# A change to a kernel

A Trainium2 kernel in raw Bass. Each change is traced through the code before it is run; then its result is given, and at the end why.

## The inputs

From the reference program:

~~~python
D_MODEL = 1024
BATCH = 1
SEQ = 512
DEPTH = 1
DEC_BATCH = 8
DEC_SEQ = 1
PAST_LEN = 1024
PAGE_SIZE = 128
N_META = 16
N_HEADS = 8
HEAD_DIM = 64
ATTN_WIDTH = N_HEADS * HEAD_DIM
N_IDX_HEADS = 8
IDX_DIM = 64
TOPK_MAX = 256
N_BUCKETS = 32
MAX_DISTANCE = 128
POOL_WINDOWS = (2, 4, 8, 16)
POOL_GROUPS = 4
POOL_WIDTH = D_MODEL // 2
POOL_GROUP_DIM = POOL_WIDTH // POOL_GROUPS
POOL_STATE = 15
N_EXPERTS = 32
TOP_EXPERTS = 4
D_EXPERT = D_MODEL
SWIGLU_LIMIT = 7.0
SWIGLU_ALPHA = 1.702
MOE_BLOCK = 64
Q_BLOCK = 128
EPS = 1e-6
SEG_WIDTHS = (ATTN_WIDTH, ATTN_WIDTH, ATTN_WIDTH, N_IDX_HEADS * IDX_DIM, IDX_DIM, N_IDX_HEADS, POOL_WIDTH, D_MODEL, D_MODEL)
IN_WIDTH = sum(SEG_WIDTHS)
kernel_name = 'dsa_pool_moe_hybrid_step'
_drawn_inputs = setup_inputs
def setup_inputs(seed: int = 0) -> dict:
    key = jax.random.key(seed)
    ks = jax.random.split(key, 24)
    f32 = jnp.float32
    n_pages = PAST_LEN // PAGE_SIZE
    n_used = DEC_BATCH * n_pages
    n_pool = n_used + n_used // 4
    def nrm(k, shape, scale):
        return jax.random.normal(k, shape, f32) * scale
    return {
        'x_prompt': nrm(ks[0], (BATCH, SEQ, D_MODEL), 1.0),
        'x_sample': nrm(ks[1], (DEC_BATCH, DEC_SEQ, D_MODEL), 1.0),
        'cache_k': nrm(ks[2], (DEPTH, n_pool, PAGE_SIZE, N_HEADS, HEAD_DIM), 1.0),
        'cache_v': nrm(ks[3], (DEPTH, n_pool, PAGE_SIZE, N_HEADS, HEAD_DIM), 1.0),
        'cache_kidx': nrm(ks[4], (DEPTH, n_pool, PAGE_SIZE, IDX_DIM), 1.0),
        'state_pool': nrm(ks[5], (DEPTH, DEC_BATCH, POOL_STATE, POOL_WIDTH), 1.0),
        'page_table': jax.random.permutation(ks[6], n_pool)[:n_used].reshape(DEC_BATCH, n_pages).astype(jnp.int32),
        'meta_tokens': nrm(ks[7], (N_META, D_MODEL), 1.0),
        'rel_bias': nrm(ks[8], (N_BUCKETS, N_HEADS), 0.5),
        'g_mix': 1.0 + nrm(ks[9], (DEPTH, D_MODEL), 0.05),
        'w_in': nrm(ks[10], (DEPTH, D_MODEL, IN_WIDTH), D_MODEL ** -0.5),
        'w_pool_mix': nrm(ks[11], (DEPTH, POOL_GROUPS, POOL_GROUP_DIM, POOL_GROUP_DIM), POOL_GROUP_DIM ** -0.5),
        'pool_scale': 1.0 + nrm(ks[12], (DEPTH, POOL_WIDTH), 0.05),
        'w_br_attn': nrm(ks[13], (DEPTH, ATTN_WIDTH, D_MODEL), ATTN_WIDTH ** -0.5),
        'w_br_pool': nrm(ks[14], (DEPTH, POOL_WIDTH, D_MODEL), POOL_WIDTH ** -0.5),
        'w_out': nrm(ks[15], (DEPTH, D_MODEL, D_MODEL), D_MODEL ** -0.5),
        'g_ffn': 1.0 + nrm(ks[16], (DEPTH, D_MODEL), 0.05),
        'w_router': nrm(ks[17], (DEPTH, D_MODEL, N_EXPERTS), D_MODEL ** -0.5),
        'b_router': nrm(ks[18], (DEPTH, N_EXPERTS), 0.01),
        'w_gate_up': nrm(ks[19], (DEPTH, N_EXPERTS, D_MODEL, 2 * D_EXPERT), D_MODEL ** -0.5),
        'b_gate_up': nrm(ks[20], (DEPTH, N_EXPERTS, 2 * D_EXPERT), 0.01),
        'w_down': nrm(ks[21], (DEPTH, N_EXPERTS, D_EXPERT, D_MODEL), D_EXPERT ** -0.5),
        'b_down': nrm(ks[22], (DEPTH, N_EXPERTS, D_MODEL), 0.01),
        'g_final': 1.0 + nrm(ks[23], (D_MODEL,), 0.05),
    }
def setup_inputs(seed=0):
    import zlib
    import numpy as np
    out = dict(_drawn_inputs(seed))
    spreads = {}
    factors = {'b_gate_up': 8.0, 'b_down': 8.0}
    for name, (base, spread) in spreads.items():
        noise = np.random.default_rng([zlib.crc32(name.encode()), seed]).standard_normal(out[name].shape)
        drawn = base * np.exp(spread * noise) if base else spread * noise
        out[name] = jnp.asarray(drawn.astype(out[name].dtype))
    for name, factor in factors.items():
        out[name] = (out[name] * factor).astype(out[name].dtype)
    return out
~~~

## The kernel

This version passes the check below. Parts that the changes do not touch are left out, as marked.

~~~python
from contextlib import ExitStack
import concourse.bass as bass
import numpy as np
from concourse import mybir
F32 = mybir.dt.float32
F32R = mybir.dt.float32r
I32 = mybir.dt.int32
U32 = mybir.dt.uint32
ALU = mybir.AluOpType
ACT = mybir.ActivationFunctionType
AX = mybir.AxisListType
POOL = mybir.EngineType.Pool
SP = mybir.EngineType.SP
P = 128
D = 1024
KD = D // P
META, SEQ, NS = 16, 512, 8
NP_ = META + SEQ
NT = NP_ + NS
HALF = NT // 2
NTILE = 5
TAIL = NT - 4 * P
H, HD = 8, 64
# ... lines 24 to 42 left out
RING = 4096
KEYS = [min(P * (t + 1), NP_) for t in range(NTILE)]
ROWS = [P, P, P, P, META]
# ... lines 46 to 50 left out
def build_step(nc, xT, xnat, consts, g_mix, w_mt, w_wi, w_v, w_mix, pool_scale, w_bra, w_brp, w_out,
# ... lines 52 to 55 left out
    with ctx:
        def sb(name, shape, dt=F32):
            return ctx.enter_context(nc.sbuf_tensor(name, shape, dt))
        def sem(name):
            return ctx.enter_context(nc.semaphore(name))
# ... lines 61 to 65 left out
        W6 = sb("weight_ring", [P, 6 * RING])
# ... lines 67 to 86 left out
        with ExitStack() as early:
            HR, QK, QI, VN = [early.enter_context(nc.sbuf_tensor(name, [P, n], F32)) for name, n in
# ... lines 89 to 94 left out
        def part(region, at, *shape):
            n = int(np.prod(shape))
            v = region[:, at:at + n]
            names = "abcd"[:len(shape)]
            if len(shape) == 1:
                return v
            return v.rearrange(f"p ({' '.join(names)}) -> p {' '.join(names)}", **dict(zip(names[1:], shape[1:])))
        def slot(n):
            return n * RING
        ident = cst[:, C_ID:C_ID + P]
# ... lines 105 to 113 left out
        head8 = cst[:, C_H8:C_H8 + H]
        wsel = cst[0:64, C_WSEL:C_WSEL + NS]
        valid = cst[:, C_VALID:C_VALID + 1]
        x_in = part(X1, 0, KD, NT)
        sq = part(X2, 0, KD, NT)
# ... lines 119 to 125 stand in the diff
        wring = part(WR, 0, 4, 1024)
        w_v_sb = part(W6, slot(5), KD, AW)
        kv = [part(W6, slot(n), NPAGE, AW) for n in range(2)]
        pT = part(W6, slot(2), PG, PAD + NT)
        pool_a = part(W6, slot(2) + 2208, PAD + NT)
        pool_b = part(W6, slot(2) + 2760, PAD + NT)
        mix_sb = part(W6, slot(2) + 3312, PG, P)
        wi_sb = part(W6, slot(2) + 3824, KD, H)
        vexp = part(W6, slot(2) + 2208, 2, AW)
        pt = [part(W6, slot(2) + 512 * n, 512) for n in range(4)]
        causal0 = part(W6, slot(2) + 2048, P)
        strip = part(W6, slot(3), H, STRIP)
        score = part(W6, slot(3) + H * STRIP, SCORE_W)
        score_s = part(W6, slot(3) + H * STRIP + SCORE_W, KEYS_S)
        zi = part(W6, slot(3) + H * STRIP + SCORE_W + 1032, 320)
        lg = [part(W6, slot(5) + 528 * n, 528) for n in range(4)]
        mb = [part(W6, slot(2) + 3232, 528), part(W6, slot(5) + 2112, 528)]
        lg_s = part(W6, slot(5), 2, 257)
        ptz = part(W6, slot(5) + 514, 16, P)
        om = part(W6, slot(5) + 2562, 2, AW)
        bias_sb = part(W6, slot(3) + H * STRIP + SCORE_W + 1032, 256)
        kidx = part(HR, 0, 4, KEYS_S)
        relu_p = [part(X2, 528 * n, 528) for n in range(2)]
        relu_s = part(X2, 1056, KEYS_S)
        stT = part(X2, 2112, PG * NS, 15)
        zq = part(X2, 2592, 1040)
# ... lines 152 to 158 stand in the diff
        def hf(t):
            return part(X2, D * t, D) if t < 4 else part(VN, D, D)
        zrow = part(VN, 2 * D, 512)
        hfT = [part(QI, n * 1024, KD, P) for n in range(2)]
# ... lines 163 to 198 left out
        esum = small(109, 40)
        rsum = small(149, 40)
# ... lines 201 to 210 left out
        PS = ctx.enter_context(nc.psum_tensor("PS", [P, 8, 512], F32))
        PSF = PS[:, :, :].rearrange("p a b -> p (a b)")
        def bank(n, w=512, at=0):
            return PSF[:, 512 * n + at:512 * n + at + w]
# ... lines 215 to 233 stand in the diff
        S = {n: sem(n) for n in names}
        w_full = [sem(f"w_full{n}") for n in range(4)]
        kv_full = [sem(f"kv_full{n}") for n in range(2)]
        r_full = [sem(f"ring_full{n}") for n in range(6)]
# ... lines 238 to 241 left out
        J_SS, J_QI, J_KI, J_WI, J_K, J_Q, J_P, J_V, J_MIX, J_GATE = 0, 1, 5, 6, 7, 11, 15, 19, 24, 28
# ... lines 243 to 246 left out
        def job_of(n):
            if n < 5:
                return J_QI + n
            if n < N_MT:
                return J_K + n - 5
            return J_GATE + n - N_MT if n < N_MT + 3 * KD else J_A + n - N_MT - 3 * KD
        DOTS = [(t, h) for t in (4, 3, 2, 1) for h in range(H)]
        HEADS = [(t, h) for t in range(NTILE) for h in range(H)]
        def link(eng, ins, name, count):
            count[0] += 1
            ins.then_inc(S[name], 1)
            eng.wait_ge(S[name], count[0])
        block = ctx.enter_context(nc.Block())
        @block.sync
        def _(sp):
            def item(n):
                if n >= 4:
                    sp.wait_ge(S["proj_done"], job_of(n - 4) + 1)
# ... lines 265 to 299 left out
            sp.wait_ge(S["dots_ready"], len(DOTS))
            sp.wait_ge(S["zi_set"], 16 * 16)
            sp.dma_start(o_state, state[:, 1:, :]).then_inc(S["out_done"], 16)
# ... lines 303 to 308 left out
            sp.wait_ge(S["dots_ready"], len(DOTS) + 1)
# ... lines 310 to 314 left out
            sp.wait_ge(S["act_taken"], J_V + NTILE)
            sp.dma_start(o_kT, kT).then_inc(S["out_done"], 16)
            sp.dma_start(o_kiT, kiT[0:64, :]).then_inc(S["out_done"], 16)
            sp.wait_ge(S["pool_done"], PG)
            sp.dma_start(o_v[0:4 * P].rearrange("(t p) x -> p t x", p=P), vN[:, 0:4, :]).then_inc(S["out_done"], 16)
            sp.dma_start(o_v[4 * P:NT], vN[0:TAIL, 4, :]).then_inc(S["vtail_out"], 16)
            sp.wait_ge(S["vtail_out"], 16)
            for b in range(NS):
                sp.dma_start(vexp[8 * (b % 4):8 * (b % 4) + 8, b // 4, :], o_v[NP_ + b].partition_broadcast(8)).then_inc(S["vnew_in"], 16)
# ... lines 324 to 328 left out
            def ring_load(c, e):
                if c < CHUNKS:
                    src = w_gu[bass.ds(e, 1), c].rearrange("a p x -> (a p) x")
                else:
                    src = w_down[bass.ds(e, 1), c - CHUNKS].rearrange("a p x -> (a p) x")
                sp.dma_start(W6[:, slot(c):slot(c + 1)], src).then_inc(r_full[c], 16)
# ... lines 335 to 341 stand in the diff
                sp.dma_start(xn(t)[0:TROWS[t]], xnat[t * P:t * P + TROWS[t]]).then_inc(S["xn_in"], 16)
            for c in range(2, 6):
                ring_load(c, 0)
            sp.dma_start(b_gu_sb, b_gu).then_inc(S["bgu_in"], 16)
            sp.wait_ge(S["proj_done"], J_A + KD)
# ... lines 347 to 349 left out
            for t in range(NTILE):
                sp.wait_ge(S["dve_taken"], KD + t + 1)
                sp.dma_start(y_acc[t * P:t * P + TROWS[t]], xn(t)[0:TROWS[t]]).then_inc(S["acc_init"], 16)
                sp.wait_ge(S["hf_done"], t + 1)
                sp.dma_start(h_rows[t * P:t * P + TROWS[t]], hf(t)[0:TROWS[t]]).then_inc(S["acc_init"], 16)
            for c in range(2):
                ring_load(c, 0)
            sp.wait_ge(S["acc_init"], 16 * 2 * NTILE)
# ... lines 358 to 373 left out
            sp.wait_ge(S["all_added"], 1)
            for t in range(NTILE):
                sp.dma_start(yf[0:TROWS[t], t, :], y_acc[t * P:t * P + TROWS[t]]).then_inc(yf_full[t], 16)
            for t in range(NTILE):
                sp.wait_ge(S["fin_y"], t + 1)
                sp.dma_start(o_y[t * P:t * P + TROWS[t]], yf[0:TROWS[t], t, :]).then_inc(S["out_done"], 16)
            sp.wait_ge(S["out_done"], 16 * (4 + NTILE))
        @block.gpsimd
        def _(po):
            n = [0]
            po.wait_ge(S["cst_in"], 16)
            po.memset(ones[:, :], 1.0).then_inc(S["ones_set"], 1)
            po.memset(eps_t, EPS).then_inc(S["eps_set"], 1)
            po.wait_ge(S["ones_set"], 1)
            po.wait_ge(S["eps_set"], 1)
            link(po, po.memset(zi, 0.0), "po_step", n)
# ... lines 390 to 396 left out
            po.wait_ge(S["act_taken"], J_QI + 4)
            ziv = zi.rearrange("p (j x) -> p j x", x=80)
            for r in range(2):
# ... lines 400 to 406 stand in the diff
                po.wait_ge(S["kinew_set"], r + 1)
            po.wait_ge(S["act_taken"], J_WI + 1)
            po.dma_start(wi_row, wi_nat[META:META + NS, 4, :]).then_inc(S["wi_out"], 16)
# ... lines 410 to 412 left out
            po.tensor_scalar(wblk[0:64], wsel, wcol[0:64], None, ALU.mult).then_inc(S["wblk_done"], 1)
# ... lines 414 to 418 left out
            for i, t in enumerate((4, 3, 2, 1)):
                po.wait_ge(S["acc_done"], H * (i + 1))
                v = score[0:ROWS[t], SCORE_AT[t] + P * t:SCORE_AT[t] + KEYS[t]]
                po.affine_select(out=v, in_=v, compare_op=ALU.is_ge, fill=NONCAUSAL, base=0,
                                 pattern=[[-1, ROWS[t]]], channel_multiplier=1).then_inc(S["causal_done"], 1)
                po.wait_ge(S["causal_done"], i + 1)
            po.wait_ge(S["pool_pad"], 1)
            po.wait_ge(S["stT_in"], 16)
            for g in range(PG):
                w = 2 << g
                po.wait_ge(S["act_taken"], J_P + g + 1)
                src = pT[:, g, :]
                for s in range(g + 1):
                    dst = pool_a if s % 2 == 0 else pool_b
                    link(po, po.tensor_tensor(dst[:, PAD:PAD + NP_], src[:, PAD:PAD + NP_],
                                              src[:, PAD - (1 << s):PAD + NP_ - (1 << s)], ALU.add), "po_step", n)
                    src = dst
                sd = src[:, PAD + NP_:PAD + NT]
                st = stT[:, NS * g:NS * g + NS, :]
                link(po, po.tensor_tensor(sd, pT[:, g, PAD + NP_:PAD + NT], st[:, :, 14], ALU.add), "po_step", n)
                for k in range(2, w):
                    link(po, po.tensor_tensor(sd, sd, st[:, :, 15 - k], ALU.add), "po_step", n)
                link(po, po.tensor_tensor(src[:, PAD:2 * PAD], src[:, PAD:2 * PAD], rcnt[:, g, :], ALU.mult), "po_step", n)
                link(po, po.tensor_scalar(src[:, 2 * PAD:], src[:, 2 * PAD:], 1.0 / w, None, ALU.mult), "po_step", n)
                po.dma_start(o_pT[:, g, :], pT[:, g, PAD + NP_ - 15:PAD + NT]).then_inc(S["ztmp_in"], 16)
                po.wait_ge(S["ztmp_in"], 16 * (g + 1))
                po.tensor_tensor(pT[:, g, PAD:], src[:, PAD:], pT[:, g, PAD:], ALU.subtract).then_inc(S["pool_done"], 1)
                po.wait_ge(S["pool_done"], g + 1)
            po.wait_ge(S["act_taken"], J_V + NTILE)
# ... lines 448 to 457 stand in the diff
                po.wait_ge(S["b_mult"], d + 1)
            po.wait_ge(S["act_taken"], J_A)
            link(po, po.memset(causal0, 0.0), "po_step", n)
            link(po, po.affine_select(out=causal0, in_=causal0, compare_op=ALU.is_ge, fill=OUT, base=0,
                                      pattern=[[-1, P]], channel_multiplier=1), "po_step", n)
            po.wait_ge(S["strip_in"], 16)
            for i, (t, h) in enumerate(HEADS):
                if i == 1:
                    po.wait_ge(S["attn_s_done"], 2)
                if h == 0 and t:
                    po.wait_ge(S["mask_done"], t)
                if i >= 2:
                    po.wait_ge(S["lgp_done"], i - 1)
                r, w = ROWS[t], KEYS[t]
                m = causal0 if t == 0 else score[:, SCORE_AT[t]:SCORE_AT[t] + w]
                po.tensor_tensor(mb[i % 2][0:r, 0:w], m[0:r], strip[0:r, h, 512 - P * t:512 - P * t + w], ALU.add)\
                    .then_inc(S["mb_done"], 1)
                po.wait_ge(S["mb_done"], i + 1)
            po.wait_ge(S["m_done"], KD)
            link(po, po.memset(zrow[0:CAP], 0.0), "po_step", n)
            for a in range(2):
                po.dma_start(y_acc[NT:NT + CAP, 512 * a:512 * a + 512], zrow[0:CAP]).then_inc(scat[a], 16)
                po.wait_ge(scat[a], 16)
                po.dma_start(h_rows[NT:NT + CAP, 512 * a:512 * a + 512], zrow[0:CAP]).then_inc(S["zero_rows"], 16)
            po.wait_ge(S["zero_rows"], 32)
            po.wait_ge(S["acc_init"], 16 * 2 * NTILE)
            def gather(b, e, u):
                po.wait_ge(S["idx_ready"], b * SELS + e + 1)
                po.sem_inc(S["pool_may"], 1)
                po.indirect_dma_start(xg[u][0:CAP], None, h_rows, bass.IndirectOffsetOnAxis(ap=idx_i[u][0:CAP, :], axis=0))\
                    .then_inc(gath[u], 16)
            def experts(b):
                gather(b, 0, 0)
                with po.Fori(0, NE // 2) as i:
                    for u in range(2):
# ... lines 493 to 499 left out
                        po.sem_inc(S["pool_may"], 1)
# ... lines 501 to 510 left out
            po.memset(spare, 0.0).then_inc(S["all_added"], 1)
        @block.scalar
        def _(act):
            def take(j, dst, src, func=ACT.Copy, scale=1.0):
                act.wait_ge(S["proj_done"], j + 1)
                return nc.scalar.activation(dst, src, func, scale=scale)
            def wide(j):
                return PB[j % 2][:, :, 0:HALF]
            def halves(ap):
                return ap.rearrange("p (a b) -> p a b", a=2)
            for k in range(KD):
                if k % 2 == 0:
                    act.wait_ge(x_full[k // 2], 16)
                act.activation(sq[:, k, :], x_in[:, k, :], ACT.Square).then_inc(S["sq_done"], 1)
            act.wait_ge(S["eps_set"], 1)
# ... lines 526 to 533 stand in the diff
            nc.scalar.activation(wi_nat[:, 0:4, :], PB[J_WI % 2][:, 0, 0:32].rearrange("p (t h) -> p t h", h=H), ACT.Copy)
            nc.scalar.activation(wi_nat[0:TAIL, 4, :], PB[J_WI % 2][0:TAIL, 0, 32:40], ACT.Copy).then_inc(S["act_taken"], 1)
            for i, (t, h) in enumerate(DOTS):
# ... lines 537 to 543 stand in the diff
            act.wait_ge(S["dots_ready"], len(DOTS) + 1)
            act.activation(relu_s[0:64], PSF[0:64, 4 * 512:4 * 512 + KEYS_S], ACT.Relu).then_inc(S["relu_done"], 1)
            for c in range(4):
                take(J_Q + c, halves(qT[:, c, :]), wide(J_Q + c), scale=HD ** -0.5).then_inc(S["act_taken"], 1)
            act.wait_ge(S["act_taken"], J_Q + 4)
            act.wait_ge(S["zq_zero"], 1)
            for hp in range(2):
# ... lines 551 to 559 stand in the diff
            for t in range(NTILE):
                r = TROWS[t]
                take(J_V + t, vN[0:r, t, :], PB[(J_V + t) % 2][0:r, 0, :]).then_inc(S["act_taken"], 1)
            for g in range(PG):
                act.wait_ge(S["small_in"], 96)
                take(J_MIX + g, halves(pT[:, g, PAD:]), wide(J_MIX + g), scale=psc_sb[:, g:g + 1]).then_inc(S["act_taken"], 1)
            act.wait_ge(S["acc_done"], len(DOTS))
            act.wait_ge(S["sidx_taken"], 1)
            act.wait_ge(S["pool_done"], PG)
            for d in range(KD):
                j = J_GATE + 3 * d
                take(j, halves(sbb[:, d, :]), wide(j), ACT.Sigmoid).then_inc(S["act_taken"], 1)
                if d == 0:
                    act.wait_ge(S["out_done"], 16 * 4)
                else:
                    act.wait_ge(S["b_mult"], d)
                act.wait_ge(S["proj_done"], j + 2)
                nc.scalar.activation(halves(btmp), wide(j + 1), ACT.Copy).then_inc(S["act_taken"], 1)
                take(j + 2, halves(sga[:, d, :]), wide(j + 2), ACT.Sigmoid).then_inc(S["act_taken"], 1)
                if d == 0:
                    act.wait_ge(S["nmax_s"], 1)
# ... lines 581 to 583 left out
            def pt_out(i):
                t = HEADS[i][0]
                act.wait_ge(S["pt_ready"], i + 1)
                if i >= 4:
                    act.wait_ge(S["pv_pair"], i // 2 - 1)
                r, nk = ROWS[t], -(-KEYS[t] // P)
                if t < 4:
                    act.activation(pt[i % 4][:, 0:nk * r], PTB[i % 2][:, 0:nk * r], ACT.Copy).then_inc(S["pt_taken"], 1)
                else:
                    act.activation(pt[i % 4][:, 0:4 * r], PTB[i % 2][:, 0:4 * r], ACT.Copy)
                    act.activation(pt[i % 4][0:META, 4 * r:5 * r], PTB[i % 2][0:META, 4 * r:5 * r], ACT.Copy).then_inc(S["pt_taken"], 1)
            def ao_out(t):
                act.wait_ge(S["pv_pair"], 4 * t + 4)
                r = ROWS[t]
                act.activation(attnT[:, :, P * t:P * t + r], AO[t % 2][:, 0:4 * r].rearrange("p (c r) -> p c r", c=4), ACT.Copy)\
                    .then_inc(S["ao_taken"], 1)
            for i, (t, h) in enumerate(HEADS):
                r, w = ROWS[t], KEYS[t]
                act.wait_ge(S["lgp_done"], i + 1)
                act.activation(lg[i % 4][0:r, 0:w], lg[i % 4][0:r, 0:w], ACT.Exp, bias=nmax[0:r, i:i + 1], scale=-1.0,
                               accum_out=esum[0:r, i:i + 1]).then_inc(S["exp_done"], 1)
                if i >= 2:
                    pt_out(i - 2)
                if h == 3 and t:
                    ao_out(t - 1)
            pt_out(len(HEADS) - 2)
            pt_out(len(HEADS) - 1)
            ao_out(NTILE - 1)
            def hfT_out(t):
                r = TROWS[t]
                act.wait_ge(S["hfT_ready"], t + 1)
                if t >= 2:
                    act.wait_ge(S["router_ready"], t - 1)
                act.activation(hfT[t % 2][:, :, 0:r], PSF[:, 3072:3072 + KD * r].rearrange("p (k r) -> p k r", k=KD),
                               ACT.Copy).then_inc(S["hfT_taken"], 1)
            for t in range(NTILE):
# ... lines 620 to 622 left out
                act.activation(hf(t)[0:r], xn(t)[0:r], ACT.Square, accum_out=rms[0:r, t:t + 1]).then_inc(S["row_ms"], 1)
                act.wait_ge(S["row_ms"], 2 * t + 1)
                act.activation(rms[0:r, t:t + 1], rms[0:r, t:t + 1], ACT.Sqrt, bias=eps_t[0:r], scale=1.0 / D).then_inc(S["row_ms"], 1)
# ... lines 626 to 628 left out
            act.wait_ge(S["sel_ready"], 1)
            act.activation(rt_w, rt_w, ACT.Exp).then_inc(S["sel_ready"], 1)
            def hTe_out(n):
                act.wait_ge(S["xt_ready"], n)
                act.activation(hTe.rearrange("p (a k) s -> p a (k s)", a=2), PS[:, 2:4, 0:4 * CAP], ACT.Copy).then_inc(S["hTe_ready"], 1)
            def high(ne, f):
                act.wait_ge(r_full[CHUNKS + f // 4], (ne + 1) * 16)
                act.wait_ge(S["part_used"], ne * KD + f + 1)
                act.activation(w_hi[:, f % 4, :], W6[:, slot(4) + D * f:slot(4) + D * f + D], ACT.Copy).then_inc(S["w_high"], 1)
            def experts(b):
                hTe_out(b * SELS + 1)
                with act.Fori(0, NE // 2) as i:
                    for u in range(2):
                        e = i * 2 + u
                        for c in range(CHUNKS):
                            act.wait_ge(S["clamp_done"], (b * NE + e) * CHUNKS + c + 1)
                            act.activation(sg_t[c % 2], gu_t[c % 2][:, 0:2, :], ACT.Sigmoid, scale=1.702).then_inc(S["sig_done"], 1)
# ... lines 646 to 651 left out
                        act.activation(ysc[u][0:CAP], PSF[0:CAP, 4 * 512:6 * 512], ACT.Copy, scale=gcol[u][0:CAP]).then_inc(S["y_ready"], 1)
            act.wait_ge(S["cnt_ready"], 1)
            act.sem_inc(S["y_ready"], 1)
# ... lines 655 to 666 left out
        def _(pe):
            used = [0]
            def free(j):
                if j < 2:
                    return
                if j - 2 < J_A:
                    pe.wait_ge(S["act_taken"], j - 1)
                else:
                    pe.wait_ge(S["dve_taken"], j - 1 - J_A)
            def project(j, lhs, rhs, nk, item=True, rows=P):
# ... lines 677 to 684 left out
                mm.then_inc(S["proj_done"], 1)
# ... lines 686 to 690 left out
            pe.wait_ge(S["ones_set"], 1)
# ... lines 692 to 697 left out
            mm.then_inc(S["proj_done"], 1)
            pe.wait_ge(w_full[0], 16)
            for k in range(KD):
                pe.wait_ge(S["h_done"], k + 1)
                for a in range(2):
                    mm = pe.matmul(PB[J_QI % 2][:, a, 0:HALF], w(k), hk(k)[:, HALF * a:HALF * a + HALF], start=(k == 0), stop=(k == KD - 1))
            mm.then_inc(S["proj_done"], 1)
            used[0] = 1
            for c in range(1, 4):
                project(J_QI + c, w, hk, KD)
            project(J_KI, w, hk, KD)
            free(J_WI)
            pe.wait_ge(S["small_in"], 96)
            for t in range(NTILE):
                for k in range(KD):
                    mm = pe.matmul(PB[J_WI % 2][0:TROWS[t], 0, H * t:H * t + H], hT[:, k, P * t:P * t + TROWS[t]], wi_sb[:, k, :],
# ... lines 714 to 731 stand in the diff
            for a in range(3):
                lo, hi = 512 * a, min(KEYS_S, 512 * a + 512)
                for j in range(4):
                    mm = pe.matmul(PSF[0:64, 4 * 512 + lo:4 * 512 + hi], zi[:, 64 * j:64 * j + 64], kidx[:, j, lo:hi],
                                   start=(j == 0), stop=(j == 3))
            mm.then_inc(S["dots_ready"], 1)
            project(J_Q, w, hk, KD)
            pe.wait_ge(S["relu_done"], len(DOTS) + 1)
            pe.wait_ge(S["wblk_done"], 1)
            for a in range(3):
                lo, hi = 512 * a, min(KEYS_S, 512 * a + 512)
                mm = pe.matmul(PSF[0:NS, 4 * 512 + lo:4 * 512 + hi], wblk[0:64], relu_s[0:64, lo:hi], start=True, stop=True)
            mm.then_inc(S["dots_ready"], 1)
            for c in range(1, 4):
                project(J_Q + c, w, hk, KD)
            def qk_sample(b):
                g, m = divmod(b, 4)
                if b == 0:
                    pe.wait_ge(S["zq_done"], 4)
                    pe.wait_ge(S["sidx_taken"], 1)
# ... lines 752 to 764 left out
            for t in range(NTILE):
# ... lines 766 to 769 left out
                mm.then_inc(S["proj_done"], 1)
                if PG + t < NS:
                    qk_sample(PG + t)
            for g in range(PG):
                pe.wait_ge(S["pool_done"], g + 1)
# ... lines 775 to 781 left out
            mm.then_inc(S["Lqk_done"], 1)
# ... lines 783 to 785 left out
            def sample_max_back():
                pe.wait_ge(S["mq_done"], 1)
                pe.transpose(bank(7, 2, P), mq4, ident[0:2, 0:2]).then_inc(S["mb_ready"], 1)
            def sample_sums():
                pe.wait_ge(S["exps_done"], 2)
                pe.matmul(bank(7, 2, 132), same32, es2, start=True, stop=True).then_inc(S["sums_ready"], 1)
            def sample_turn():
                pe.wait_ge(S["ps_norm"], 2)
# ... lines 794 to 796 left out
                mm.then_inc(S["psT_ready"], 1)
            def pv_sample(b):
# ... lines 799 to 801 left out
                if b == 0:
                    pe.wait_ge(S["ptz_done"], 2)
# ... lines 804 to 808 left out
                if m == 3:
                    pe.wait_ge(S["vnew_in"], 16 * NS)
                    pe.matmul(O_g[g][0:32], dnew[:, g, :], vexp[0:32, g, :], start=False, stop=True, skip_group_check=True)\
                        .then_inc(S["og_ready"], 1)
            def sample_out(g):
                pe.wait_ge(S["om_done"], g + 1)
                for c in range(4):
                    mm = pe.matmul(bank(7 - 3 * g, 4, 4 * c), om[:, g, P * c:P * c + P], selm, start=True, stop=True)
                mm.then_inc(S["as_ready"], 1)
            pm = lambda k: pT[:, k, PAD:]
            for d in range(KD):
# ... lines 820 to 823 left out
                if d == 0:
                    sample_max()
                    pe.wait_ge(S["act_taken"], J_MIX + PG)
# ... lines 827 to 835 left out
                    pv_sample(2 * d - 3)
                if d >= 6:
                    sample_out(d - 6)
            def logits(i):
# ... lines 840 to 854 stand in the diff
                    z = min(KEYS[t], a + P)
                    mm = pe.transpose(PTB[i % 2][0:z - a, a // P * r:a // P * r + r], lg[i % 4][0:r, a:z], ident[0:r, 0:r])
                mm.then_inc(S["pt_ready"], 1)
            def values(c, t):
                i = H * t + 2 * c
                r = ROWS[t]
                pe.wait_ge(S["pt_taken"], i + 2)
                if c == 0 and t >= 2:
                    pe.wait_ge(S["ao_taken"], t - 1)
                for a in range(0, KEYS[t], P):
                    z = min(KEYS[t], a + P)
                    for hp in range(2):
                        mm = pe.matmul(AO[t % 2][64 * hp:64 * hp + 64, c * r:c * r + r], vN[0:z - a, a // P, P * c + HD * hp:P * c + HD * hp + HD],
# ... lines 868 to 885 stand in the diff
                project(J_A + d, w, lambda k: attnT[:, k, :], 4)
            pe.wait_ge(S["m_done"], KD)
            pe.wait_ge(S["wo0_in"], 16)
            pe.wait_ge(S["wo1_in"], 16)
            def hf_turn(t):
# ... lines 891 to 894 left out
                for k in range(KD):
                    mm = pe.transpose(PSF[:, 3072 + r * k:3072 + r * k + r], hf(t)[0:r, P * k:P * k + P], ident[0:r, 0:r])
                mm.then_inc(S["hfT_ready"], 1)
            def route(t):
# ... lines 899 to 904 left out
                mm.then_inc(S["router_ready"], 1)
            for t in range(NTILE):
# ... lines 907 to 911 left out
                mm.then_inc(S["proj_done"], 1)
# ... lines 913 to 922 left out
            pe.matmul(bank(6, NE, NE * NTILE), ones[:, :], rt_before[:, NTILE, :], start=True, stop=True).then_inc(S["rank_ready"], 1)
# ... lines 924 to 927 left out
            pe.transpose(bank(5, P)[0:NE], rt_g[:, 4, :], ident).then_inc(S["gtr_ready"], 1)
# ... lines 929 to 939 left out
            def experts(b):
# ... lines 941 to 943 left out
                with pe.Fori(0, NE // 2) as i:
                    for u in range(2):
# ... lines 946 to 964 left out
                        for f in range(KD):
                            if f % 2 == 0:
                                pe.wait_ge(S["act_ready"], ne * CHUNKS + f // 2 + 1)
# ... lines 968 to 974 left out
            pe.sem_inc(S["part_used"], 4)
# ... lines 976 to 980 left out
            pe.wait_ge(S["all_added"], 1)
# ... lines 982 to 990 left out
        def _(dve):
            n = [0]
            L = lambda ins: link(dve, ins, "dve_step", n)
# ... lines 994 to 1001 stand in the diff
            for k in range(KD):
                dve.scalar_tensor_tensor(out=hT[:, k, :], in0=x_in[:, k, :], scalar=gmix_sb[:, k:k + 1], in1=KI[:, :],
                                         op0=ALU.mult, op1=ALU.mult).then_inc(S["h_done"], 1)
            dve.wait_ge(S["act_taken"], J_WI + 1)
            for i, (t, h) in enumerate(DOTS):
                dve.wait_ge(S["relu_done"], i + 1)
                r, w = ROWS[t], KEYS[t]
                sc = score[0:r, SCORE_AT[t]:SCORE_AT[t] + w]
                rl = relu_p[i % 2][0:r, 0:w]
                if h == 0:
                    dve.tensor_scalar(sc, rl, wi_nat[0:r, t, h:h + 1], None, ALU.mult).then_inc(S["acc_done"], 1)
                else:
                    dve.wait_ge(S["acc_done"], i)
                    dve.scalar_tensor_tensor(out=sc, in0=rl, scalar=wi_nat[0:r, t, h:h + 1], in1=sc,
                                             op0=ALU.mult, op1=ALU.add).then_inc(S["acc_done"], 1)
            dve.wait_ge(S["dots_ready"], len(DOTS) + 2)
            dve.tensor_copy(score_s[0:NS], PSF[0:NS, 4 * 512:4 * 512 + KEYS_S]).then_inc(S["sidx_taken"], 1)
            dve.wait_ge(S["sidx_taken"], 1)
# ... lines 1020 to 1024 left out
            dve.tensor_scalar(score_s[0:NS], score_s[0:NS], (NONCAUSAL + TAKEN) / 2, OUT, ALU.is_gt, ALU.mult).then_inc(S["smask_done"], 1)
            dve.wait_ge(S["Lqk_done"], 1)
# ... lines 1027 to 1033 left out
            dve.wait_ge(S["mxT_ready"], 1)
            L(dve.tensor_reduce(mq, bank(7, P)[0:2].rearrange("g (j x) -> g x j", j=4), AX.X, ALU.max))
            dve.tensor_scalar(mq4.rearrange("g (j x) -> g j x", j=4), mq.unsqueeze(1).broadcast_to([2, 4, 32]), -1.0, None, ALU.mult)\
                .then_inc(S["mq_done"], 1)
            dve.wait_ge(S["mb_ready"], 1)
            dve.tensor_copy(nmx2, bank(7, 2, P)).then_inc(S["nmax_s"], 1)
            def top_tile(t):
# ... lines 1041 to 1044 left out
                dve.tensor_scalar(sc, sc, (NONCAUSAL + TAKEN) / 2, OUT, ALU.is_gt, ALU.mult).then_inc(S["mask_done"], 1)
# ... lines 1046 to 1048 left out
            for g in range(2):
                dve.tensor_scalar(lg_s[:, g, :], lg_s[:, g, :], rs2[:, g:g + 1], None, ALU.mult).then_inc(S["ps_norm"], 1)
            dve.wait_ge(S["ps_norm"], 2)
            for g in range(2):
                ins = dve.tensor_scalar(dnew[:, g, :], ident[0:32, 0:32], lg_s[0:32, g, 256:257], None, ALU.mult)
            ins.then_inc(S["ptz_done"], 1)
            dve.wait_ge(S["psT_ready"], 1)
            for m in range(4):
                ins = dve.tensor_copy(ptz[:, :, 40 * m:40 * m + 8], bank(7).rearrange("p (q x) -> p q x", x=32)[:, :, 8 * m:8 * m + 8])
            ins.then_inc(S["ptz_done"], 1)
            for t in (2, 3, 4):
                top_tile(t)
            for g in range(2):
                dve.wait_ge(S["og_ready"], g + 1)
                dve.tensor_tensor(om[:, g, :].rearrange("p (h d) -> p h d", h=H), O_g[g].rearrange("p (h d) -> p h d", h=H),
                                  head8.unsqueeze(2).broadcast_to([P, H, HD]), ALU.mult).then_inc(S["om_done"], 1)
            dve.wait_ge(S["act_taken"], J_A)
            for g in range(2):
# ... lines 1067 to 1078 stand in the diff
                dve.wait_ge(S["mb_done"], i + 1)
                if i >= 4:
# ... lines 1081 to 1089 stand in the diff
                dve.wait_ge(S["proj_done"], j + 1)
                m = sga[:, d, :].rearrange("p (a b) -> p a b", a=2)
                dve.tensor_tensor(m, PB[j % 2][:, :, 0:HALF], m, ALU.mult).then_inc(S["dve_taken"], 1)
                dve.wait_ge(S["dve_taken"], d + 1)
                dve.tensor_tensor(sga[:, d, :], sga[:, d, :], sbb[:, d, :], ALU.add).then_inc(S["m_done"], 1)
            def norm_rows(t):
                r = TROWS[t]
                dve.wait_ge(S["row_ms"], 2 * t + 2)
                L(dve.reciprocal(rms[0:r, t:t + 1], rms[0:r, t:t + 1]))
                dve.scalar_tensor_tensor(out=hf(t)[0:r], in0=xn(t)[0:r], scalar=rms[0:r, t:t + 1], in1=gffn[0:r],
                                         op0=ALU.mult, op1=ALU.mult).then_inc(S["hf_done"], 1)
            def find(t):
                r = TROWS[t]
                dve.wait_ge(S["router_ready"], t + 1)
                dve.tensor_tensor(rt_log[0:r, t, :], bank(4 + t % 2, NE)[0:r], rt_br[0:r], ALU.add).then_inc(S["log_taken"], 1)
# ... lines 1105 to 1108 left out
            for t in range(NTILE):
                j, r = J_WO + t, TROWS[t]
                dve.wait_ge(S["proj_done"], j + 1)
# ... lines 1112 to 1126 left out
            dve.tensor_tensor(rt_w, top_v[:, :, 0:TOPE], top_v[:, :, 0:1].broadcast_to([P, NTILE, TOPE]), ALU.subtract).then_inc(S["sel_ready"], 1)
# ... lines 1128 to 1132 left out
            for t in range(NTILE):
                ins = dve.tensor_tensor(rt_before[:, t + 1, :], rt_before[:, t, :], rt_m[:, t, :], ALU.add)
# ... lines 1135 to 1137 left out
            dve.wait_ge(S["sel_ready"], 2)
# ... lines 1139 to 1328 left out
~~~

## The check

Each version is built for the chip and then run in the instruction-level simulator with its race detector on. The run must end, and the outputs must be finite and agree with the reference within bounds. A version can fail by a data race, a semaphore race, a deadlock, NaN or inf, wrong values, a read of memory that it has not written, or a refusal by the build. The simulator fills memory that was never written with NaN and refuses most reads of bytes that still belong to an earlier tile. The race detector takes semaphore waits and drains, with what follows from them, as order. Queue order serves between TensorE's matmuls and transposes, except in the row-tile case below; on another engine it does not order a compute instruction's write after an earlier compute instruction's read, whatever the distance. It also counts as data races, when nothing orders them, two engines on one PSUM bank and 32-partition quadrant, reads included; two matmuls from different row tiles of one tiling mode into one bank and quadrant; and two Pool instructions in which different Q7 cores both read or both write the same 16 partitions, the cores being counted from each operand's start partition. A wait on an engine's compute instruction covers its earlier compute instructions. Most reads of SBUF or PSUM bytes last written under another tensor's name are refused, padding included.

## Change 1, to the kernel above

~~~diff
--- before.py
+++ after.py
@@ -119,7 +119,7 @@
         hT = part(X1, 0, KD, NT)
         qT = part(QK, 0, 4, NT)
         kT = part(QK, 4 * NT, 4, NT)
-        qi_v = [part(QI, 0, 4, NT), part(W6, 0, 4, NT)]
+        qiT = part(QI, 0, 4, NT)
         attnT = part(X1, 0, 4, NT)
         kiT = KI[:, :]
         vN = part(VN, 0, NTILE, AW)
@@ -152,7 +152,7 @@
         sga = part(HR, 0, KD, NT)
         sbb = part(X2, 0, KD, NT)
         btmp = KI[:, :]
-        qz = [qi_v[0], qT]
+        rsum_x = part(W6, slot(5) + 2640, H, HD)
         wo = [part(W6, slot(n), KD, 512) for n in range(2)]
         def xn(t):
             return part(QK, D * t, D) if t < 4 else part(VN, 0, D)
@@ -215,19 +215,21 @@
         PB = [PS[:, 0:2, :], PS[:, 2:4, :]]
         AB = [PSF[:, 4 * 512:6 * 512], PSF[:, 6 * 512:8 * 512]]
         SB_ = [PSF[:, 0:1024], PSF[:, 6 * 512:8 * 512]]
+        DB = [AB[0], AB[1], PSF[:, 0:1024], PSF[:, 1024:2048]]
         PTB = [bank(2), bank(3)]
+        RX = [bank(1, 3 * P, P), bank(7, P, P)]
         L_g = [bank(4, 256), bank(5, 256)]
         L_n = [bank(6, 1)[0:32], bank(7, 1)[0:32]]
         O_g = [bank(5), bank(6)]
         AO = [bank(4), bank(5)]
-        names = """Lqk_done acc_done acc_init act_ready act_taken all_added ao_taken as_ready attn_s_done b_mult
+        names = """Lqk_done acc_done acc_init act_ready act_taken all_added ao_scaled ao_taken as_ready attn_s_done b_mult
         bd_in bgu_in bias_in causal_done clamp_done cmp_ready cnt_ready cst_in log_taken w_high w_split part_used act_done act_high
         dots_ready dve_step dve_taken eps_set exp_done exps_done fin_gb fin_rs fin_sq fin_y gT_done
         gated gb_ready gmix_in gtr_ready gu_ready gu_taken hTe_ready h_done hfT_ready hfT_taken hf_done
         idx_ready kidx_in kinew_set kvu late_in lgp_done lgs_done m_done m_ready mask_done mb_done
-        mb_ready mq_done mxT_ready nmax_s og_ready om_done ones_set out_done p_norm po_step pool_done
-        pool_may pool_pad proj_done psT_ready ps_norm pt_ready pt_taken ptz_done pv_pair qz_done
-        qi_zero qz_zero rank_ready relu_done router_ready row_ms s_ready sel_ready sidx_taken sig_done
+        mb_ready mq_done mxT_ready nmax_s og_ready om_done ones_set out_done po_step pool_done
+        pool_may pool_pad proj_done psT_ready ps_norm pt_ready pt_taken ptz_done pv_pair rsum_set rsumT_ready
+        rank_ready relu_done router_ready row_ms s_ready sel_ready sidx_taken sig_done
         slot5_set slot_ready slots_moved small_in smask_done sq_done stT_in strip_in sums_ready
         unused_done up_done vnew_in vtail_out wblk_done wcol_in wi_out wo0_in wo1_in wv_in xn_in
         xt_ready y_ready zero_rows zi_set zq_done zq_zero ztmp_in""".split()
@@ -335,7 +337,7 @@
             sp.wait_ge(S["kvu"], 2 * NS)
             sp.dma_start(wo[0], w_out[0]).then_inc(S["wo0_in"], 16)
             sp.dma_start(wo[1], w_out[1]).then_inc(S["wo1_in"], 16)
-            sp.wait_ge(S["ao_taken"], NTILE)
+            sp.wait_ge(S["ao_scaled"], NTILE + 1)
             for n in range(N_MT + 4 + 3 * KD, ITEMS):
                 item(n)
             for t in range(NTILE):
@@ -400,7 +402,7 @@
                 for hp in range(2):
                     for j in range(4):
                         po.dma_start(ziv[64 * r:64 * r + 64, j, 8 * r + hp:8 * r + hp + 8:2],
-                                     qi_v[hp][64 * hp:64 * hp + 64, :, NP_ + r + 2 * j], allow_slow_non_contiguous=True).then_inc(S["zi_set"], 16)
+                                     qiT[64 * hp:64 * hp + 64, :, NP_ + r + 2 * j], allow_slow_non_contiguous=True).then_inc(S["zi_set"], 16)
             po.wait_ge(S["act_taken"], J_KI + 1)
             for r in range(2):
                 po.tensor_copy(kidx[64 * r:64 * r + 64, :, PAST], kiT[64 * r:64 * r + 64, NP_ + r:NT:2]).then_inc(S["kinew_set"], 1)
@@ -448,10 +450,6 @@
             link(po, po.memset(ptz, 0.0), "po_step", n)
             po.memset(lg_s[:, :, 256:257], OUT).then_inc(S["slot5_set"], 1)
             po.wait_ge(S["slot5_set"], 1)
-            po.wait_ge(S["zq_done"], 4)
-            po.wait_ge(S["qz_done"], 1)
-            po.memset(qT[0:64], 0.0).then_inc(S["qz_zero"], 1)
-            po.wait_ge(S["qz_zero"], 1)
             for d in range(KD):
                 po.wait_ge(S["act_taken"], J_GATE + 3 * d + 2)
                 po.tensor_tensor(sbb[:, d, :], sbb[:, d, :], btmp, ALU.mult).then_inc(S["b_mult"], 1)
@@ -526,8 +524,7 @@
             act.wait_ge(S["proj_done"], 1)
             nc.scalar.activation(halves(KI[:, :]), wide(0), ACT.Sqrt, bias=eps_t, scale=1.0 / D).then_inc(S["act_taken"], 1)
             for c in range(4):
-                take(J_QI + c, halves(qi_v[0][0:64, c, :]), wide(J_QI + c)[0:64])
-                take(J_QI + c, halves(qi_v[1][64:128, c, :]), wide(J_QI + c)[64:128]).then_inc(S["act_taken"], 1)
+                take(J_QI + c, halves(qiT[:, c, :]), wide(J_QI + c)).then_inc(S["act_taken"], 1)
             act.wait_ge(S["h_done"], KD)
             take(J_KI, halves(kiT), wide(J_KI)).then_inc(S["act_taken"], 1)
             act.wait_ge(S["proj_done"], J_WI + 1)
@@ -537,7 +534,7 @@
                 act.wait_ge(S["dots_ready"], i + 1)
                 if i >= 2:
                     act.wait_ge(S["acc_done"], i - 1)
-                act.activation(relu_p[i % 2][0:ROWS[t], 0:KEYS[t]], AB[i % 2][0:ROWS[t], 0:KEYS[t]], ACT.Relu)\
+                act.activation(relu_p[i % 2][0:ROWS[t], 0:KEYS[t]], DB[i % 4][0:ROWS[t], 0:KEYS[t]], ACT.Relu)\
                     .then_inc(S["relu_done"], 1)
             for c in range(4):
                 take(J_K + c, halves(kT[:, c, :]), wide(J_K + c)).then_inc(S["act_taken"], 1)
@@ -551,9 +548,6 @@
                 for g in range(2):
                     act.activation(zq_v[64 * hp:64 * hp + 64, :, 128 * g + hp:128 * g + hp + 121:40],
                                    qT[64 * hp:64 * hp + 64, :, NP_ + 4 * g:NP_ + 4 * g + 4], ACT.Copy).then_inc(S["zq_done"], 1)
-            act.wait_ge(S["dots_ready"], len(DOTS))
-            act.wait_ge(S["zi_set"], 16 * 16)
-            act.activation(qz[0][0:64], qT[0:64], ACT.Copy).then_inc(S["qz_done"], 1)
             act.wait_ge(S["pool_pad"], 1)
             for g in range(PG):
                 take(J_P + g, halves(pT[:, g, PAD:]), wide(J_P + g)).then_inc(S["act_taken"], 1)
@@ -714,18 +708,20 @@
                                    start=(k == 0), stop=(k == KD - 1))
             mm.then_inc(S["proj_done"], 1)
             pe.wait_ge(S["act_taken"], J_KI + 1)
-            pe.wait_ge(S["qi_zero"], 2)
             for i, (t, h) in enumerate(DOTS):
-                if i >= 2:
-                    pe.wait_ge(S["relu_done"], i - 1)
+                if i == 2:
+                    pe.wait_ge(S["act_taken"], J_WI + 1)
+                if i >= 4:
+                    pe.wait_ge(S["relu_done"], i - 3)
+                hp = 64 * (h % 2)
                 for a in range(0, KEYS[t], 512):
                     z = min(KEYS[t], a + 512)
-                    mm = pe.matmul(AB[i % 2][0:ROWS[t], a:z], qi_v[h % 2][:, h // 2, P * t:P * t + ROWS[t]], kiT[:, a:z],
+                    mm = pe.matmul(DB[i % 4][0:ROWS[t], a:z], qiT[hp:hp + 64, h // 2, P * t:P * t + ROWS[t]], kiT[hp:hp + 64, a:z],
                                    start=True, stop=True)
                 mm.then_inc(S["dots_ready"], 1)
+            pe.wait_ge(S["relu_done"], len(DOTS))
             for c in range(4):
                 project(J_K + c, w, hk, KD)
-            pe.wait_ge(S["relu_done"], len(DOTS))
             pe.wait_ge(S["zi_set"], 16 * 16)
             pe.wait_ge(S["kinew_set"], 2)
             pe.wait_ge(S["kidx_in"], 16 * NS * NPAGE)
@@ -840,15 +836,16 @@
                 t, h = HEADS[i]
                 if i >= 2:
                     pe.wait_ge(S["lgp_done"], i - 1)
+                hp = 64 * (h % 2)
                 for a in range(0, KEYS[t], 512):
                     z = min(KEYS[t], a + 512)
-                    mm = pe.matmul(SB_[i % 2][0:ROWS[t], a:z], qz[h % 2][:, h // 2, P * t:P * t + ROWS[t]], kT[:, h // 2, a:z],
+                    mm = pe.matmul(SB_[i % 2][0:ROWS[t], a:z], qT[hp:hp + 64, h // 2, P * t:P * t + ROWS[t]], kT[hp:hp + 64, h // 2, a:z],
                                    start=True, stop=True)
                 mm.then_inc(S["s_ready"], 1)
             def turn(i):
                 t, h = HEADS[i]
                 r = ROWS[t]
-                pe.wait_ge(S["p_norm"], i + 1)
+                pe.wait_ge(S["exp_done"], i + 1)
                 if i >= 2:
                     pe.wait_ge(S["pt_taken"], i - 1)
                 for a in range(0, KEYS[t], P):
@@ -868,18 +865,31 @@
                                        pt[(i + hp) % 4][0:z - a, a // P * r:a // P * r + r], start=(a == 0), stop=(z == KEYS[t]))
                 mm.then_inc(S["pv_pair"], 1)
             pe.wait_ge(S["act_taken"], J_A)
-            pe.wait_ge(S["qz_done"], 1)
-            pe.wait_ge(S["qz_zero"], 1)
             logits(0)
             pe.wait_ge(S["attn_s_done"], 2)
-            for i in range(1, len(HEADS) + 3):
-                if i < len(HEADS):
-                    logits(i)
-                if 2 <= i < len(HEADS) + 2:
-                    turn(i - 2)
-                if i >= 4 and i % 2 == 0:
-                    values((i - 4) % H // 2, (i - 4) // H)
-            pe.wait_ge(S["ao_taken"], NTILE)
+            logits(1)
+            def turn_sums(t):
+                r = ROWS[t]
+                pe.wait_ge(S["rsum_set"], t + 1)
+                if t:
+                    pe.wait_ge(S["ao_scaled"], t + 1)
+                for c in range(4):
+                    out = RX[0][:, c * r:c * r + r] if c < 3 else RX[1][:, 0:r]
+                    mm = pe.transpose(out, rsum_x[0:r, 2 * c:2 * c + 2, :].rearrange("p a d -> p (a d)"), ident[0:r, 0:r])
+                mm.then_inc(S["rsumT_ready"], 1)
+            PAIRS = len(HEADS) // 2
+            for m in range(1, PAIRS + 2):
+                if m < PAIRS:
+                    logits(2 * m)
+                    logits(2 * m + 1)
+                if m <= PAIRS:
+                    turn(2 * m - 2)
+                    turn(2 * m - 1)
+                if m >= 2:
+                    values((2 * m - 4) % H // 2, (2 * m - 4) // H)
+                if m % 4 == 1 and m > 4:
+                    turn_sums(m // 4 - 1)
+            pe.wait_ge(S["ao_scaled"], NTILE + 1)
             pe.wait_ge(S["lgp_done"], len(HEADS))
             pe.wait_ge(S["pt_taken"], len(HEADS))
             for d in range(KD):
@@ -994,8 +1004,6 @@
             dve.memset(pT[:, :, 0:PAD], 0.0)
             dve.memset(pool_a[:, 0:PAD], 0.0)
             dve.memset(pool_b[:, 0:PAD], 0.0).then_inc(S["pool_pad"], 1)
-            for hp in range(2):
-                dve.memset(qi_v[hp][64 - 64 * hp:128 - 64 * hp], 0.0).then_inc(S["qi_zero"], 1)
             dve.wait_ge(S["act_taken"], 1)
             L(dve.reciprocal(KI[:, :], KI[:, :]))
             dve.wait_ge(S["gmix_in"], 16)
@@ -1067,12 +1075,21 @@
                 dve.wait_ge(S["as_ready"], g + 1)
                 dve.tensor_copy(attnT[:, :, NP_ + 4 * g:NP_ + 4 * g + 4], bank(7 - 3 * g, 16).rearrange("p (c m) -> p c m", c=4))\
                     .then_inc(S["attn_s_done"], 1)
-            def normalise(i):
-                t, h = HEADS[i]
-                p = lg[i % 4][0:ROWS[t], 0:KEYS[t]]
-                dve.wait_ge(S["exp_done"], i + 1)
-                L(dve.reciprocal(rsum[0:ROWS[t], i:i + 1], esum[0:ROWS[t], i:i + 1]))
-                dve.tensor_scalar(p, p, rsum[0:ROWS[t], i:i + 1], None, ALU.mult).then_inc(S["p_norm"], 1)
+            def spread_sums(t):
+                r = ROWS[t]
+                dve.wait_ge(S["exp_done"], H * t + H)
+                if t:
+                    dve.wait_ge(S["rsumT_ready"], t)
+                L(dve.reciprocal(rsum[0:r, H * t:H * t + H], esum[0:r, H * t:H * t + H]))
+                dve.tensor_copy(rsum_x[0:r], rsum[0:r, H * t:H * t + H].unsqueeze(2).broadcast_to([r, H, HD])).then_inc(S["rsum_set"], 1)
+            def scale_out(t):
+                r = ROWS[t]
+                dve.wait_ge(S["ao_taken"], t + 1)
+                dve.wait_ge(S["rsumT_ready"], t + 1)
+                o = attnT[:, :, P * t:P * t + r]
+                L(dve.tensor_tensor(o[:, 0:3, :], RX[0][:, 0:3 * r].rearrange("p (c r) -> p c r", c=3), o[:, 0:3, :], ALU.mult))
+                dve.tensor_tensor(o[:, 3, :], RX[1][:, 0:r], o[:, 3, :], ALU.mult).then_inc(S["ao_scaled"], 1)
+            dve.sem_inc(S["ao_scaled"], 1)
             for i, (t, h) in enumerate(HEADS):
                 r, w = ROWS[t], KEYS[t]
                 dve.wait_ge(S["s_ready"], i + 1)
@@ -1081,9 +1098,12 @@
                     dve.wait_ge(S["pt_ready"], i - 3)
                 dve.tensor_tensor_reduce(lg[i % 4][0:r, 0:w], SB_[i % 2][0:r, 0:w], mb[i % 2][0:r, 0:w], -1.0, 3.0e38,
                                          ALU.add, ALU.min, nmax[0:r, i:i + 1]).then_inc(S["lgp_done"], 1)
-                if i:
-                    normalise(i - 1)
-            normalise(len(HEADS) - 1)
+                if t and h == 1:
+                    spread_sums(t - 1)
+                if t and h == 7:
+                    scale_out(t - 1)
+            spread_sums(NTILE - 1)
+            scale_out(NTILE - 1)
             dve.wait_ge(S["b_mult"], KD)
             for d in range(KD):
                 j = J_A + d
~~~

### Trace

1. The hunks in order.
- `qi_v` (QI plus W6 at 0) becomes one `qiT` in QI.
- `qz` goes; `rsum_x` is W6 slot(5)+2640, 512 floats.
- `DB` = banks 4-5, 6-7, 0-1, 2-3. `RX[0]` = bank 1 columns 128..511; `RX[1]` = bank 7 columns 128..255. Semaphores added: ao_scaled, rsum_set, rsumT_ready; removed: p_norm, qz_done, qz_zero, qi_zero.
- SP waits `ao_scaled >= 6`.
- The zi DMAs read `qiT`.
- Pool loses the qT memset, with its waits on zq_done and qz_done.
- ACT takes `qiT` whole; Relu reads `DB[i % 4]`.
- ACT loses the qz copy, with its waits `dots_ready >= 32` and `zi_set`.
- PE dots use 64-row operands at partition `hp`, with new waits.
- `logits` uses 64-row operands; `turn` waits on exp_done.
- The PE loop runs in pairs and adds `turn_sums`.
- DVE loses the qi memsets; `normalise` becomes `spread_sums` and `scale_out`.

2. Are the dot banks free when written? J_KI = 5 uses PB[1] (banks 2-3), J_WI = 6 uses PB[0] (banks 0-1). i = 2 writes DB[2] after `act_taken >= J_WI + 1` = 7, which the second wi copy raises. i = 3 writes DB[3] after `act_taken >= 6`. For i >= 4, `relu_done >= i - 3` means Relu i-4 has read the same buffer; i = 31 waits for 28. The K projections into banks 0-3 now follow `relu_done >= 32`. The bank reuse is covered.

3. Do dots from different row tiles share a bank unordered? Even heads sit at row 0, odd heads at row 64. DB index i % 4 has the parity of h, since H = 8, so banks 4-5 and 0-1 take row 0 only and banks 6-7 and 2-3 row 64 only. The Trainium skill, "PSUM — Partial Sum Buffer", forbids different row tiles on one bank at once. `SB_[i % 2]` has the same parity, so logits keep the tiles apart too. Operand start partitions match: `qiT[hp:hp + 64]` with `kiT[hp:hp + 64]`. `kiT[64:128]` must repeat the index key. The old odd head contracted `qi_v[1]` rows 64..127 against those rows, so the product is the same.

4. Removed waits. The qz copy overwrote QI, so it needed dots_ready and zi_set. QI is next written as `hfT`, after `hfT_ready`, far behind PE's own `zi_set` wait. The Pool memset wrote qT, which is now only read. PE reads qT in logits after `act_taken >= J_A`, which covers the J_Q takes. W6 slot 0 loses a user. No access loses its order here.

5. Where does `rsum_x` lie, and who used those bytes? It covers 2640..3151 of slot 5. `mb[1]` ends at 2112 + 528 = 2640, so the two only touch. `om` covers 2562..3585 and overlaps; PE reads it in `sample_out`. DVE waits `as_ready >= 2` before the HEADS loop, and that count is raised by the last matmul of `sample_out(1)`. DVE's own writes to `om` precede `om_done`, which PE waited for. `spread_sums(0)` writes rows 0:r before PE reads them behind `rsum_set`. Rewrites wait `rsumT_ready >= t`. This closes.

6. Does the reordered loop deadlock? For m = 1, logits(2) and logits(3) need lgp_done 1 and 2. turn(0) and turn(1) need exp_done 1 and 2, and ACT reaches `pt_out(0)` only after exp(2). lgp(i) needs `pt_ready >= i - 3`, so lgp(4) needs turn(0), issued in m = 1.
At m = 5, `turn_sums(0)` needs rsum_set 1. DVE issues `spread_sums(0)` after lgp(9), which needs logits(9) (m = 4) and turn(5) (m = 3), then exp_done 8. values(3,0) at m = 5 needs `pt_taken >= 8`, from pt_out(7) at ACT i = 9.
`ao_out(0)` sits at ACT i = 11 and needs pv_pair 4, from m = 5. `scale_out(0)` follows lgp(15), which needs turn(11) at m = 6. `turn_sums(1)` at m = 9 waits ao_scaled 2, which is available.
The last trip, m = 21, runs values(3,4) and turn_sums(4). The latter needs ao_scaled 5 from `scale_out(3)` at i = 39, and rsum_set 5. The final count is 1 + 5 = 6 = NTILE + 1. No cycle appears.

7. Does RX collide with the logits buffers? `SB_[0]` covers banks 0-1 and `SB_[1]` banks 6-7. KEYS = 128, 256, 384, 512, 528. Only tile 4 reaches columns 512..527, which are banks 1 and 7, columns 0..15, partitions 0:16, quadrant 0. RX spans all 128 partitions of banks 1 and 7. The columns are disjoint, but bank and quadrant are shared, so each pair of accesses by two engines needs order.

8. PE write of `turn_sums(3)` against DVE reads. It is issued at m = 17, after logits(34), logits(35), turn(32), turn(33) and values(3,3). DVE reads bank 1 in lgp(32) and lgp(34), and bank 7 in lgp(33) and lgp(35). What has PE waited for?
- logits(35) waited `lgp_done >= 34`, which covers lgp(33).
- turn(33) waited exp_done 34 and `pt_taken >= 32`; pt_out(31) is at ACT i = 33.
- values(3,3), with i = 30, waited `pt_taken >= 32`.
- `rsum_set >= 4` comes from `spread_sums(3)`, issued after lgp(33).
- `ao_scaled >= 4` comes from `scale_out(2)` at i = 31.
None of these covers lgp(34) or lgp(35). In the other direction, lgp(34) waits s_ready 35, mb_done 35 and `pt_ready >= 31`. All are met by instructions ahead of `turn_sums(3)`, and `rsumT_ready >= 4` is first awaited in `scale_out(3)` at i = 39. So the transposes into bank 1 and DVE's read of bank 1, quadrant 0, in lgp(34) are unordered. The same holds for bank 7 and lgp(35). This is a PSUM bank conflict between two engines.

9. The other RX accesses. `scale_out(3)` reads banks 1 and 7 after lgp(39), whose s_ready 40 covers every logits write. `turn_sums(4)` waits ao_scaled 5, which covers all lgp reads. `scale_out(2)` follows lgp(31), which raises lgp_done 32. logits(32) waits only `lgp_done >= 31` and writes bank 1, while `scale_out(2)` reads RX[0] in bank 1. logits(33) waits lgp_done 32, raised before `scale_out(2)`, and writes bank 7 while RX[1] is read. Both pairs are unordered and come earlier than step 8, at m = 16.

10. The semaphore ao_scaled. `dve.sem_inc` is followed by five instruction increments from DVE. The wait for 2 needs both the seed and `scale_out(0)`, so no count can be met by a different set of increments.

11. Values and legality. A transposed `rsum_x` pair puts head 2c on partitions 0..63 and head 2c+1 on 64..127, matching AO. Each `tensor_tensor` has one PSUM input. RX[0] needs 3r = 384 columns, ending at 512. `scale_out` rewrites attnT after ao_taken. The arithmetic matches the old normalisation.

12. Weighing. The build should succeed, and there is no deadlock before tile 4. The first fault is the unordered pair of step 9: PE's logits(32) and logits(33) writing banks 1 and 7 against DVE's `scale_out(2)`. Step 8 repeats the conflict one trip later. Both follow from missing waits, whatever the schedule. The forecast is a data race on PSUM.

Verdict before the run: it fails with a data race (chance of passing: 6 in 100).

### Result

The version failed with a data race.

~~~text
PsumBankConflict: PSUM bank conflict (core 0): PE WRITE(PS) and the earlier DVE READ(PS) both use PSUM bank 1, partitions 0-31, and nothing orders them: the earlier instruction is DVE instruction #338 and engine PE is only synchronized with DVE instructions through #335.
Prior Instruction I-8366 : DVE TensorTensor wait:S[rsumT_ready]>=3 out=[dt.float32@region_x1_set+256:[[4288, 128], [536, 3], [1, 128]]] in=[dt.float32@PS_set+640:[[4096, 128], [1, 384]], dt.float32@region_x1_set+256:[[4288, 128], [536, 3], [1, 128]]] op=AluOpType.mult  update:S[dve_step]++1
Current Instruction I-5978 :  PE Matmult out=[dt.float32@PS_set+512:[[4096, 16], [1, 16]]] in=[dt.float32@region_qk_set+2656:[[4288, 64], [1, 16]], dt.float32@region_qk_set+512:[[4288, 64], [1, 16]]] start_tensor_calc=True stop_tensor_calc=True tile_size=(64, 32) tile_position=(0, 0)  update:S[s_ready]++1
~~~

## Trying a fix

Step 9 found this: I-5978 is `logits(32)` writing bank 1; DVE #338 is `scale_out(2)`; PE is synchronized only through #335. A repair can order `scale_out(2)` before `logits(32)` and 33, and, for step 8's slip, `lgp(34)` and `lgp(35)` before `turn_sums(3)`.

~~~diff
--- before.py
+++ after.py
@@ -837,4 +837,6 @@
                 if i >= 2:
                     pe.wait_ge(S["lgp_done"], i - 1)
+                if i == H * (NTILE - 1):
+                    pe.wait_ge(S["ao_scaled"], NTILE - 1)
                 hp = 64 * (h % 2)
                 for a in range(0, KEYS[t], 512):
@@ -874,4 +876,6 @@
                 if t:
                     pe.wait_ge(S["ao_scaled"], t + 1)
+                if t == NTILE - 2:
+                    pe.wait_ge(S["lgp_done"], H * (NTILE - 1) + 4)
                 for c in range(4):
                     out = RX[0][:, c * r:c * r + r] if c < 3 else RX[1][:, 0:r]
~~~

`ao_scaled` reaches 4 by the seed and `scale_out(0)` to `scale_out(2)`; the last needs only `turn_sums(2)` and logits through 31, all issued before. `lgp_done` 36 needs `logits(35)`, `turn(31)` and mask sum 35, none behind `turn_sums(3)`. So both pairs gain order without a cycle. The remaining risk is a later fault that this stop hid, in the last `turn_sums` or the projections; that risk looks small. Chance of passing: 87 in 100.

The patched version passed the check.

The run confirms that the two waits give the check the order it wanted and that no deadlock follows; the patched version was not run on a chip. The patch cures the fault. It gives up the overlap of `logits(32)` with `scale_out(2)`, and of `turn_sums(3)` with `lgp(34)` and `lgp(35)`. "the last needs only `turn_sums(2)` and logits through 31" is too narrow: `scale_out(2)` also waits `ao_taken >= 3`. Issuing `turn_sums(3)` ahead of `logits(34)` might replace the second wait; no run tested either wait alone.

## Why change 1 failed

Disjoint columns do not separate two engines: one bank and 32-partition quadrant need order, by the check's rule and the Trainium skill, "PSUM — Partial Sum Buffer". That page says a chip raises `PSUM_COLLISION` and returns wrong reads if the accesses overlap in time. Before the change no `RX` existed, so DVE read banks 1 and 7 in this loop only in its `lgp` instructions, and the `lgp_done` waits in `logits` covered those.

The trace in hindsight. Step 9 decided it, and step 7 supplied the spill of tile 4's logits, columns 512..527, into the two banks of `RX`.

Step 3 inferred the contents of `kiT[64:128]` from the old contraction. Step 4's remark that qT "is now only read" is too broad: after SP's wait `ao_scaled >= 6`, the `xn` loads write the same QK bytes. That wait puts them behind the last logits, so this slip did not cause the failure. The further conflicts (bank 7 in step 9, `turn_sums(3)` against lgp(34) and lgp(35) in step 8) were not reported, since the check stopped first. The patched version orders them too: PE waits `ao_scaled >= 4` before logits(32), and `lgp_done >= 36` before `turn_sums(3)`. Its pass does not show that each of them would have failed alone.

To carry over. When a change puts a new PSUM buffer into spare columns of a bank that another buffer reaches, work out on which loop trips that buffer spills into the bank, and find what orders each pair of accesses there by two different engines, by bank and quadrant, not by column.
